# A change to a kernel

A Trainium2 kernel in raw Bass. Each change is traced through the code before it is run; then its result is given, and at the end why.

## The inputs

From the reference program:

~~~python
D_MODEL = 1024
BATCH = 1
SEQ = 1024
DEPTH = 1
DA_HEADS = 4
DA_HALF = 64
DA_VDIM = 2 * DA_HALF
DA_WIDTH = DA_HEADS * DA_VDIM
ROPE_THETA = 500000.0
ROPE_DIM = DA_HALF // 4
QBLK = 128
RET_HEADS = 4
RET_KDIM = 128
RET_VDIM = 128
RET_WIDTH = RET_HEADS * RET_VDIM
RET_THETA = 10000.0
RCHUNK = 128
SPLIT_SIZES = [DA_WIDTH, DA_WIDTH, DA_WIDTH,
               RET_HEADS * RET_KDIM, RET_HEADS * RET_KDIM, RET_WIDTH, RET_WIDTH,
               D_MODEL, D_MODEL]
IN_COLS = sum(SPLIT_SIZES)
N_GROUPS = 4
EXPERTS_PER_GROUP = 8
N_EXPERTS = N_GROUPS * EXPERTS_PER_GROUP
TOP_K = 2
EXPERT_FF = 512
MOE_BLOCK = 128
EPS = 1e-6
kernel_name = "hybrid_diffattn_retention_hiermoe"
_drawn_inputs = setup_inputs
def setup_inputs(seed: int = 0) -> dict:
    key = jax.random.key(seed)
    ks = jax.random.split(key, 24)
    nrm = lambda k, shape, fan: jax.random.normal(k, shape, jnp.float32) * fan ** -0.5
    gain = lambda k, shape: 1.0 + 0.02 * jax.random.normal(k, shape, jnp.float32)
    L = DEPTH
    x = jax.random.normal(ks[0], (BATCH, SEQ, D_MODEL), jnp.float32)
    offsets = jax.random.randint(ks[1], (BATCH, 1), 0, 1024, jnp.int32)
    positions = (offsets + jnp.arange(SEQ, dtype=jnp.int32)[None, :]).astype(jnp.int32)
    return {
        "x": x,
        "positions": positions,
        "norm1_g": gain(ks[2], (L, D_MODEL)),
        "w_in": nrm(ks[3], (L, D_MODEL, IN_COLS), D_MODEL),
        "q_norm_g": gain(ks[4], (L, DA_HALF)),
        "k_norm_g": gain(ks[5], (L, DA_HALF)),
        "lambda_q1": 0.1 * jax.random.normal(ks[6], (L, DA_HALF), jnp.float32),
        "lambda_k1": 0.1 * jax.random.normal(ks[7], (L, DA_HALF), jnp.float32),
        "lambda_q2": 0.1 * jax.random.normal(ks[8], (L, DA_HALF), jnp.float32),
        "lambda_k2": 0.1 * jax.random.normal(ks[9], (L, DA_HALF), jnp.float32),
        "diff_subln_g": gain(ks[10], (L, DA_VDIM)),
        "ret_gn_g": gain(ks[11], (L, RET_WIDTH)),
        "ret_gn_b": 0.02 * jax.random.normal(ks[12], (L, RET_WIDTH), jnp.float32),
        "w_branch_a": nrm(ks[13], (L, DA_WIDTH, D_MODEL), DA_WIDTH),
        "w_branch_b": nrm(ks[14], (L, RET_WIDTH, D_MODEL), RET_WIDTH),
        "w_out": nrm(ks[15], (L, D_MODEL, D_MODEL), D_MODEL),
        "norm2_g": gain(ks[16], (L, D_MODEL)),
        "w_group_router": nrm(ks[17], (L, D_MODEL, N_GROUPS), D_MODEL),
        "b_group_router": 0.01 * jax.random.normal(ks[18], (L, N_GROUPS), jnp.float32),
        "w_expert_router": nrm(ks[19], (L, D_MODEL, N_EXPERTS), D_MODEL),
        "b_expert_router": 0.01 * jax.random.normal(ks[20], (L, N_EXPERTS), jnp.float32),
        "w_gate": nrm(ks[21], (L, N_EXPERTS, D_MODEL, EXPERT_FF), D_MODEL),
        "w_up": nrm(ks[22], (L, N_EXPERTS, D_MODEL, EXPERT_FF), D_MODEL),
        "w_down": nrm(ks[23], (L, N_EXPERTS, EXPERT_FF, D_MODEL), EXPERT_FF),
    }
def setup_inputs(seed=0):
    import zlib
    import numpy as np
    out = dict(_drawn_inputs(seed))
    spreads = {}
    factors = {'q_norm_g': 3.25,
     'k_norm_g': 2.864,
     'lambda_q1': 2.716,
     'lambda_k2': 7.36,
     'diff_subln_g': 9.941,
     'ret_gn_g': 15.885,
     'ret_gn_b': 15.703,
     'b_group_router': 12.827,
     'b_expert_router': 14.238,
     'norm2_g': 4.525}
    for name, (base, spread) in spreads.items():
        noise = np.random.default_rng([zlib.crc32(name.encode()), seed]).standard_normal(out[name].shape)
        drawn = base * np.exp(spread * noise) if base else spread * noise
        out[name] = __import__('jax').numpy.asarray(drawn.astype(out[name].dtype))
    for name, factor in factors.items():
        out[name] = (out[name] * factor).astype(out[name].dtype)
    return out
~~~

## The kernel

This version passes the check below. Parts that the changes do not touch are left out, as marked.

~~~python
from contextlib import ExitStack
import math
import numpy as np
import concourse.bass as bass
from concourse import mybir
ALU = mybir.AluOpType
ACT = mybir.ActivationFunctionType
AX_X = mybir.AxisListType.X
F32 = mybir.dt.float32
F32R = mybir.dt.float32r
I32 = mybir.dt.int32
BF16 = mybir.dt.bfloat16
DS = bass.ds
P = 128
# ... lines 15 to 20 left out
N_EXP = 32
# ... lines 22 to 26 left out
DMA = 16
# ... lines 28 to 31 left out
def expert_at(j):
    return j % N_GROUPS * 8 + j // N_GROUPS
def use_of(e, c):
    if c < 4:
        return max(6 * e - 2, 0) + c
    return min(6 * e + 8, 6 * N_EXP - 2) + c - 4
PIECES = sorted((use_of(e, c), e, c) for e in range(N_EXP) for c in range(6))
assert [q for q, _, _ in PIECES] == list(range(6 * N_EXP))
# ... lines 40 to 82 left out
def decoder_layer(nc, T):
    with ExitStack() as ctx:
# ... lines 85 to 91 left out
        def sb(name, shape, dt=F32, at=None):
            size = int(np.prod(shape[1:])) * mybir.dt.size(dt)
            return nc.alloc_sbuf_tensor_at(name, shape, dt, offset=place(size) if at is None else at)
# ... lines 95 to 98 left out
        KIB = 1024
# ... lines 100 to 119 left out
        R_HT, R_A, R_B, R_OT = place(64 * KIB), place(24 * KIB), place(32 * KIB), place(32 * KIB)
# ... lines 121 to 123 left out
        wA_in = sb("wA_in", [P, N_KD, 384], F32, at=R_A)
        wAL = sb("wAL", [P, N_KD, 384], F32R, at=R_A)
        wAH = sb("wAH", [P, N_KD, 384], F32R, at=R_A + 12 * KIB)
# ... lines 127 to 180 left out
        wC_at = [R_A, R_B]
# ... lines 182 to 196 left out
        x2T = sb("x2T", [P, 2, 4, 128], F32, at=R_A)
        x2_sq = sb("x2_sq", [P, 512], F32, at=R_A + 4 * KIB)
# ... lines 199 to 208 left out
                return nc.alloc_sbuf_tensor_at(name, shape, dt, offset=here)
            return take
        rt = region(oTH_at, oTH_end - 12 * KIB)
        consts_late.append(rt("consts_late", [P, N_CONST - LATE]))
        ssq = rt("ssq", [P, 2, 8])
        ms2 = rt("ms2", [P, 2, 8])
        rstd2 = rt("rstd2", [P, 8])
        gmax = rt("gmax", [P, 8])
        gsc = rt("gsc", [P, 4])
        gtop = rt("gtop", [P, 1])
        gneg = rt("gneg", [P, 4])
        el = rt("el", [P, 4, 8])
        vtop = rt("vtop", [P, 8, 8])
        itop = rt("itop", [P, 8], mybir.dt.uint32)
        eidx = rt("eidx", [P, 8, 2])
        posm = rt("posm", [P, 2, 32])
        pos = rt("pos", [P, 8, 2])
        wsel = rt("wsel", [P, 8, 2])
        gtf = rt("gtf", [P, 8, 2])
        cur_ids = rt("cur_ids", [P, 1], I32)
        cur_ids2 = rt("cur_ids2", [P, 1], I32)
        cur_w = rt("cur_w", [P, 1])
        cur_r = rt("cur_r", [P, 1])
        late_at = oTH_end - 12 * KIB
        before = sb("before", [P, 9, 32], F32R, at=late_at)
        count_masks = sb("count_masks", [P, 256], F32R, at=late_at + 2 * KIB)
        keyid1 = sb("keyid1", [P, 8, 2, 32], F32R, at=late_at + 4 * KIB)
        sorted3 = sb("sorted3", [P, 3, 16, 32], F32, at=late_at + 6 * KIB)
        oh = sorted3[:, 0, :, :].rearrange("p (t c) e -> p t c e", c=2)
# ... lines 238 to 244 stand in the diff
        rs = region(R_WORK + 16 * KIB, R_WORK + 20 * KIB)
        ids_rows = rs("ids_rows", [P, 256], I32)
        ids2_rows = rs("ids2_rows", [P, 256], I32)
        w_rows = rs("w_rows", [P, 256])
        r_rows = rs("r_rows", [P, 256])
        rc = region(merged_at[1] + 16 * KIB, merged_at[1] + 16 * KIB + 1152)
        counts_f = rc("counts_f", [P, 33])
        counts_i = rc("counts_i", [P, 33], I32)
        gdiff = rc("gdiff", [P, 8, 4])
        gexp = rc("gexp", [P, 8, 4])
        gsum = rc("gsum", [P, 8])
        pgrp = rc("pgrp", [P, 8])
        vdiff = rc("vdiff", [P, 8])
        vexp = rc("vexp", [P, 8])
        vden = rc("vden", [P, 8])
        ro = region(merged_at[1], merged_at[1] + 16 * KIB)
        pos_i = ro("pos_i", [P, 16], I32)
        slot_i = ro("slot_i", [P, 16], I32)
        blk_i = ro("blk_i", [P, 16], I32)
        slotf = ro("slotf", [P, 16])
        blkf = ro("blkf", [P, 16])
        key = ro("key", [P, 16])
        pick2 = [ro(f"pick2_{i}", [P, 128], F32R) for i in range(2)]
        keyid = [ro(f"keyid{i}", [P, 2, 256], F32R) for i in range(2)]
        key_w = [ro(f"key_w{i}", [P, 2, 256]) for i in range(2)]
        slot_at = [R_HT, R_HT + 16 * KIB, R_WORK, R_B, R_B + 16 * KIB, R_OT, R_OT + 16 * KIB, merged_at[1],
                   R_HT + 32 * KIB, R_HT + 48 * KIB]
        w_in6 = [sb(f"w_slot{i}", [P, 2048], F32, at=slot_at[i]) for i in range(N_SLOTS)]
# ... lines 273 to 279 stand in the diff
        hid = sb("hid", [P, 512], F32, at=R_A + 14 * KIB)
        hidH = sb("hidH", [P, 4, 128], F32R, at=R_A + 16 * KIB)
        hidL = sb("hidL", [P, 4, 128], F32R, at=R_A + 18 * KIB)
        PROJ = [psum("proj0", [P, 512]), psum("proj1", [P, 512])]
        SC = psum("scores", [P, 2, 1024])
        TB = psum("turned", [P, 512])
        OB = psum("outs", [P, 512])
        x2_dram = nc.dram_tensor("x2_rows", (1024, 1024), F32, kind="Internal").ap()
        out_rows = T["out"][0]
        w_in_v = T["w_in"][0].rearrange("(k p) c -> p k c", p=P)
        wa_v = T["w_branch_a"][0].rearrange("(k p) c -> p k c", p=P)
        wb_v = T["w_branch_b"][0].rearrange("(k p) c -> p k c", p=P)
        wo_v = T["w_out"][0].rearrange("(k p) c -> p k c", p=P)
        x_v = T["x"][0].rearrange("(i p) d -> p i d", p=P)
        out_v = T["out"][0].rearrange("(i p) d -> p i d", p=P)
        x2_v = x2_dram.rearrange("(i p) d -> p i d", p=P)
        wg_v = T["w_gate"][0].rearrange("e (p k) f -> e p (k f)", p=P)
        wu_v = T["w_up"][0].rearrange("e (p k) f -> e p (k f)", p=P)
        wd_v = T["w_down"][0].rearrange("e (p k) n -> e p (k n)", p=P)
        def bank(n):
            if n < 4:
                return SC[:, n // 2, (n % 2) * 512:(n % 2) * 512 + 512]
            return [PROJ[0], PROJ[1], TB, OB][n - 4][:, :]
        def x_bank(i, half):
            return bank(2 * half + (1 if i else 0))
        names = """pos_in late_in g1_in consts_in gains_in small_in x_in0 x_in1 x_in2 x_in3 x_sq_done x_ms_done x_rstd_done
            xn_done xT_done hH_done hL_done lam_step ang_step trig_done
            tables_made
            wA_landed wA_high wA_low wB_landed wB_high wB_low gn_landed t_free projA projB sqA_done
            vA_done ssA_done msA_done rstdA_done gainA_done normA_done ropedA qkTA qkHA scored
            negged exped sums_used probs_done aT1 aT2 pv_done o_sq o_ms o_rstd oN_done
            oTA qkS_done vg_done tanh_done cosB sinB ropedB sg_done qkTB kv_done U_done
            st_done sT_done oB bn_step bn_r onR_done gate_step gated gTB wC_landed0
            wC_landed1 wC_high wC_low oT_high oT_low gates_done ys_done sig_tanh sig_mul merged_step
# ... lines 314 to 320 stand in the diff
        FILL, ROUND = range(0, 3), range(3, 19)
        PREP_C = {3: 0, 5: 1, 6: 2}
        PREP_T = {12: 0, 15: 1, 16: 2, 17: 3}
        PREP = {3: [0, 1], 4: [2], 5: [3, 4], 6: [5], 7: [6, 7]}
        def tile_at(s):
            if s < 0:
                return None, 0, 0
            if s < 2 * N_TILES:
                return "AB"[s // N_TILES], s % N_TILES, s % N_TILES
            return "A", s - 2 * N_TILES, s - N_TILES
        def tiles_of(s, more):
            return [(None, 0, 0) if s - lag >= 2 * N_TILES and not more else tile_at(s - lag) for lag in range(4)]
        def times(eng, h, n):
            return h * n if isinstance(h, int) else eng.snap(h * n)
        def overflow(eng, block_of, first=None):
            most = eng.value_load(counts_i[0:1, 32:33], min_val=0, max_val=1024)
            with eng.If(most > BLOCK):
                if first:
                    first()
                n = eng.alloc_register()
                eng.reg_mov(n, 0)
                with eng.Fori(1, MAX_BLOCKS) as b:
                    with eng.Fori(0, N_EXP) as e:
                        held = eng.value_load(counts_i[0:1, DS(e, 1)], min_val=0, max_val=1024)
                        with eng.If(held > b * BLOCK):
                            block_of(eng.snap(n), e, b)
                            eng.reg_add(n, n, 1)
                        with eng.Else():
                            eng.nop()
                        eng.nop()
# ... lines 351 to 357 left out
        def _(sp):
# ... lines 359 to 412 left out
                if s == 9:
                    load_router()
                    sp.wait_ge(S["gates_done"], 8)
                    sp.dma_start(wD_in[0][:], wo_v[:, :, 0:512]).then_inc(S["wD_landed0"], DMA)
            sp.wait_ge(S["gates_done"], N_UNITS)
            sp.dma_start(consts_late[0][:], T["consts"][:, LATE:]).then_inc(S["late_in"], DMA)
            for j in range(4):
                sp.dma_start(x2[:, 2 * j:2 * j + 2, :], x_v[:, 2 * j:2 * j + 2, :]).then_inc(S[f"x_in{j}"], DMA)
            sp.wait_ge(S["ys_done"], N_UNITS)
            sp.dma_start(wD_in[1][:], wo_v[:, :, 512:1024]).then_inc(S["wD_landed1"], DMA)
            def load_piece(q):
                _, j, c = PIECES[q]
                e = expert_at(j)
                if q >= N_SLOTS:
                    sp.wait_ge(S["w_used"], q - N_SLOTS + 1)
                v, at = ((wg_v, wu_v)[c % 2], c // 2) if c < 4 else (wd_v, c - 4)
                sp.dma_start(w_in6[q % N_SLOTS][:], v[e][:, at * 2048:at * 2048 + 2048]).then_inc(S[f"w_land{q % N_SLOTS}"], DMA)
            sp.wait_ge(S["d_done"], 8)
            load_piece(0)
            load_piece(1)
            def store_x2(i):
                sp.wait_ge(S["x2_done"], 9 + i)
                sp.dma_start(x2_v[:, i, :], x2[:, i, :]).then_inc(S["x2_stored"], DMA)
                sp.dma_start(out_v[:, i, :], x2[:, i, :]).then_inc(S["out_stored"], DMA)
            for i in range(4):
                store_x2(i)
            load_piece(2)
            for i in range(4, N_TILES - 1):
                store_x2(i)
# ... lines 442 to 448 stand in the diff
                    sp.wait_ge(S["out_stored"], N_TILES * DMA)
                load_piece(q)
            sp.wait_ge(S["tables_done"], 2)
            def loads_again(n, e, b):
                sp.wait_ge(S["scattered"], n * DMA + DMA * N_EXP)
                for c in range(4):
                    sp.dma_start(w_in6[c][:], (wg_v, wu_v)[c % 2][e][:, (c // 2) * 2048:(c // 2) * 2048 + 2048]).then_inc(S["v_w"], DMA)
                for c in (4, 5):
                    sp.dma_start(w_in6[c][:], wd_v[e][:, (c - 4) * 2048:(c - 4) * 2048 + 2048]).then_inc(S["v_w"], DMA)
            sp.wait_ge(S["scattered"], DMA * N_EXP)
            overflow(sp, loads_again)
            sp.wait_ge(S["out_stored"], N_TILES * DMA)
        def turn_rows(pe, src_rows, dst, step, n):
            for k in range(n):
                last = pe.transpose(dst[:, k * 128:(k + 1) * 128], src_rows[:, DS(k, 128, step=step)], ident)
            return last
        def gate_up(pe, c, slot):
            for k in range(4):
                kk = (c // 2) * 4 + k
                last = split3(pe, PROJ[c % 2][:, :], (xeH[:, kk, :], xeL[:, kk, :]),
                              (w_high[slot][:, k * 512:(k + 1) * 512], w_low[slot][:, k * 512:(k + 1) * 512]),
                              kk == 0, kk == 7)
            return last
        def down(pe, c, slot):
            for k in range(2):
                kk = (c - 4) * 2 + k
                for half in range(2):
                    lo = k * 1024 + half * 512
                    last = split3(pe, SC[:, 1, half * 512:(half + 1) * 512], (hidH[:, kk, :], hidL[:, kk, :]),
# ... lines 478 to 481 left out
        def _(pe):
# ... lines 483 to 505 left out
            def head_steps(h, steps, more=True):
# ... lines 507 to 537 left out
                for s in steps:
# ... lines 539 to 552 left out
                    if u1 == "A":
# ... lines 554 to 558 left out
                        for t0 in range(0, i1 + 1, 4):
                            t1 = min(t0 + 4, i1 + 1)
                            for q_part, k_part in ((qkTH, qkTH), (qkTH, qkTL), (qkTL, qkTH)):
                                for c in range(2):
                                    r = slice(c * 64, c * 64 + 64)
                                    pe.matmul(SC[:, c, t0 * 128:t1 * 128], q_part[r, 0, :],
# ... lines 565 to 568 left out
                        for c in range(2):
                            last = pe.matmul(SC[:, c, i1 * 128:(i1 + 1) * 128], identB[:, :], causalB[:, :], start=False, stop=True)
# ... lines 571 to 732 left out
                if cnt >= 1:
                    route_half(cnt - 1)
                if cnt >= 10:
                    positions_of(cnt - 10)
                out_proj(cnt, range(5, 8))
                if cnt >= 11:
                    rows_of(cnt - 11)
            turn_half(15)
            route_half(15)
            positions_of(6)
            rows_of(5)
            positions_of(7)
            rows_of(6)
            rows_of(7)
            pe.wait_ge(S["place_step"], 24)
            pe.matmul(bank(2)[:, 0:32], count_masks[:, 128:256], before[:, 8, :], start=True, stop=True).then_inc(S["rows_mm"], 1)
            def weigh_rows():
                pe.wait_ge(S["tables_done"], 1)
                pe.wait_ge(S["route_step"], R_WEIGHTS)
                for t in range(N_TILES):
                    for c in range(2):
                        last = pe.matmul(bank(3)[:, 0:96], pick(t, c).bitcast(F32), sorted3[:, :, 2 * t + c, :],
                                         start=(t == 0 and c == 0), stop=(t == 7 and c == 1))
                last.then_inc(S["rows_mm"], 1)
            def all_tables():
                for q in range(16):
                    pe.wait_ge(S["place_step"], 24 + 5 * q + 5)
                    pe.matmul(bank(2), pick2[q % 2][:, :], keyid[q % 2][:].rearrange("p a b -> p (a b)"), start=(q == 0), stop=(q == 15)
                              ).then_inc(S["rows_mm"], 1)
# ... lines 762 to 768 stand in the diff
                    pe.wait_ge(S["w_lows"], q + 1)
                    if e == 0 and c == 0:
                        pe.wait_ge(S["x0_L"], 1)
                    if c == (2 if e == 0 else 0):
                        pe.wait_ge(S["xeL_done"], e + 1)
                    gate_up(pe, c, q % N_SLOTS).then_inc(S["w_used"], 1)
            def run_down(e):
                pe.wait_ge(S["hidL_done"], e + 1)
                pe.wait_ge(S["y_out"], e + FREE)
                if e == 0:
                    pe.wait_ge(S["rows_weighed"], 3)
                for c in (4, 5):
# ... lines 781 to 787 stand in the diff
                last.then_inc(S[done], 1)
            for e in range(N_EXP):
                pe.wait_ge(S["hid_done"], e)
                run_gate_up(e)
# ... lines 792 to 798 stand in the diff
                pe.wait_ge(S["hid_done"], e + 1)
                turn_rows(pe, hid, TB, 4, 4).then_inc(S["hidT_done"], 1)
# ... lines 801 to 807 stand in the diff
                for c in range(4):
                    gate_up(pe, c, c).then_inc(S["w_used"], 1)
                pe.wait_ge(S["hid_done"], n + (N_EXP + 1))
                turn_rows(pe, hid, TB, 4, 4).then_inc(S["hidT_done"], 1)
                pe.wait_ge(S["hidL_done"], n + (N_EXP + 1))
                for c in (4, 5):
                    down(pe, c, c).then_inc(S["w_used"], 1)
                pe.wait_ge(S["y_out"], n + (N_EXP + 1) + FREE)
            overflow(pe, block_products, all_tables)
        @block.scalar
        def _(act):
            def high(dst, src_, landed, value, done, n=1):
                act.wait_ge(landed, value)
                act.activation(dst, src_, ACT.Copy).then_inc(done, n)
            def high_C(m_value, sub, piece):
                act.wait_ge(S[f"wC_landed{sub}"], m_value)
                act.activation(wCH[sub][:, piece * 8:piece * 8 + 8, :], wC_in[sub][:, piece * 8:piece * 8 + 8, :],
                               ACT.Copy).then_inc(S["wC_high"], 1)
            def high_turned(c, th):
                act.activation(oTH[:, 2 * c:2 * c + 2, :], oT[:, 2 * c:2 * c + 2, th * 512:th * 512 + 512], ACT.Copy
                               ).then_inc(S["oT_high"], 1)
            def head_steps(h, steps, more=True):
                h8, h48, h64 = times(act, h, 8), times(act, h, 48), times(act, h, 64)
                for s in steps:
                    (u0, i0, n0), (u1, i1, n1), (u2, i2, n2), (u3, i3, n3) = tiles_of(s, more)
                    src_bank = PROJ[s % 2]
                    if u1 == "A":
                        act.wait_ge(S["qkTA"], h8 + (n1 + 1) + FREE)
                        act.activation(qkTH[:, 0:i1 + 2:i1 + 1, :], TB[:, 0:256].rearrange("p (a b) -> p a b", a=2), ACT.Copy
                                       ).then_inc(S["qkHA"], 1)
# ... lines 838 to 903 left out
                    if u1 == "A":
                        L = (i1 + 1) * 128
                        act.wait_ge(S["negged"], h8 + (n1 + 1))
                        for c in (1, 0):
                            act.activation(probs[:, c, 0:L], SC[:, c, 0:L], ACT.Exp, bias=negmax[:, c:c + 1],
# ... lines 909 to 981 left out
            for cnt in range(16):
# ... lines 983 to 989 left out
                if cnt in (9, 10):
                    high(w_high[cnt - 9][:], w_in6[cnt - 9][:], S[f"w_land{cnt - 9}"], DMA, S["w_split"])
            def high_piece(q):
                slot = q % N_SLOTS
                act.wait_ge(S[f"w_land{slot}"], DMA * (q // N_SLOTS + 1))
                act.activation(w_high[slot][:], w_in6[slot][:], ACT.Copy).then_inc(S["w_split"], 1)
            def x_scaled(turned, value, ks, count):
                act.wait_ge(S[turned], value)
                if count is not None:
                    act.wait_ge(S["xeL_done"], count)
                for k in ks:
                    act.activation(xs[:, k, :], SC[:, 0, k * 128:(k + 1) * 128], ACT.Copy, scale=g2x[:, k:k + 1]).then_inc(S["xs_done"], 1)
            def x_high(value, count=None):
                x_scaled("xeT_done", value, range(8), count)
                act.wait_ge(S["xs_done"], value * 8)
                act.activation(xeH[:], xs[:], ACT.Copy).then_inc(S["xeH_done"], 1)
            def hid_high(value):
                act.wait_ge(S["hidT_done"], value)
                act.activation(hidH[:].rearrange("p a b -> p (a b)"), TB[:, :], ACT.Copy).then_inc(S["hidH_done"], 1)
            def gate_silu(e):
                act.wait_ge(S["w_used"], use_of(e, 3) + 1)
                act.wait_ge(S["hid_done"], e)
                if e == 0:
                    act.wait_ge(S["rows_weighed"], 3)
                act.activation(silu[:], PROJ[0][:, :], ACT.Silu, scale=r_rows[:, expert_at(e):expert_at(e) + 1]).then_inc(S["silu_done"], 1)
# ... lines 1015 to 1019 left out
            for half, turned, done in ((0, "x0_T", "x0_H"), (1, "xeT_done", "xeH_done")):
# ... lines 1021 to 1023 left out
                act.activation(xeH[:, ks, :], xs[:, ks, :], ACT.Copy).then_inc(S[done], 1)
            for c in (0, 1):
                high_piece(use_of(1, c))
            for e in range(N_EXP):
                gate_silu(e)
                if e + 1 < N_EXP:
# ... lines 1030 to 1034 left out
                if e + 1 < N_EXP:
# ... lines 1036 to 1038 left out
                if e + 2 < N_EXP:
                    high_piece(use_of(e + 2, 0))
            def block_steps(n, e, b):
# ... lines 1042 to 1044 left out
                x_high(n + (N_EXP + 1))
                act.wait_ge(S["w_used"], n * 6 + (6 * N_EXP + 4))
                act.activation(silu[:], PROJ[0][:, :], ACT.Silu, scale=cur_r[:, 0:1]).then_inc(S["silu_done"], 1)
                hid_high(n + (N_EXP + 1))
                act.wait_ge(S["w_used"], n * 6 + (6 * N_EXP + 6))
                act.activation(y[:], SC[:, 1, :], ACT.Copy, scale=cur_w[:, 0:1]).then_inc(S["y_out"], 1)
            act.wait_ge(S["scattered"], DMA * N_EXP)
            overflow(act, block_steps)
        @block.gpsimd
        def _(pool):
# ... lines 1055 to 1081 left out
            def head_steps(h, steps, more=True):
                h8 = times(pool, h, 8)
                for s in steps:
# ... lines 1085 to 1091 left out
                    if u3 == "A":
                        pool.wait_ge(S["o_sq"], h8 + (n3 + 1))
                        pool.wait_ge(S["sums_used"], h * 24 + (3 * n3 + 3))
                        pool.tensor_tensor(rstd_o, ms_o, eps_o[:, i3 % 2:i3 % 2 + 1], ALU.add).then_inc(S["o_ms"], 1)
                        pool.wait_ge(S["o_ms"], h8 + (n3 + 1))
                        pool.tensor_tensor(rstd_o, rstd_o, mhalf[:, 0:1], ALU.pow).then_inc(S["o_rstd"], 1)
                    if u3 == "B":
# ... lines 1099 to 1103 left out
                        pool.tensor_tensor(onR[:], onR[:], gn_rows[:, 1, :], ALU.add).then_inc(S["gate_step"], 1)
# ... lines 1105 to 1108 left out
                    if u0 == "A":
                        pool.wait_ge(S["ssA_done"], h8 + (n0 + 1) + FREE)
                        pool.tensor_scalar(ms_qk, ms_qk, EPS, None, ALU.add).then_inc(S["msA_done"], 1)
                        pool.wait_ge(S["msA_done"], h8 + (n0 + 1))
                        pool.tensor_tensor(rstd_qk, ms_qk, mhalf[:, 0:4], ALU.pow).then_inc(S["rstdA_done"], 1)
                    if h == 0 and s < 5:
                        x_powers([s + 3])
                    if u0 == "B":
                        sin = sin_t[:, i0, 8:72].unsqueeze(1).to_broadcast([P, 2, 64])
                        pool.wait_ge(S["qkS_done"], h8 * 2 + (2 * n0 + 2) + FREE)
                        pool.wait_ge(S["ropedB"], h8 * 2 + 2 * n0 + FREE)
                        pool.tensor_tensor(qkSin[:, 0:4:2, :], qkS[:, 1:4:2, :], sin, ALU.mult).then_inc(S["sinB"], 1)
                        pool.tensor_tensor(qkSin[:, 1:4:2, :], qkS[:, 0:4:2, :], sin, ALU.mult).then_inc(S["sinB"], 1)
                    if u2 == "B":
                        pool.wait_ge(S["bn_step"], h * 24 + (3 * n2 + 3))
                        pool.tensor_tensor(bstat[:, 9:10], bstat[:, 8:9], mhalf[:, 0:1], ALU.pow).then_inc(S["bn_r"], 1)
            head_steps(0, FILL)
            for h in range(N_HEADS - 1):
                head_steps(h, ROUND)
            head_steps(N_HEADS - 1, ROUND, more=False)
            pool.wait_ge(S["router_in"], 6 * DMA)
            pool.tensor_tensor(wr[:], wr[:], g2_cols[:].unsqueeze(2).to_broadcast([P, N_KD, 36]), ALU.mult).then_inc(S["wrg_done"], 1)
            pool.wait_ge(S["n2_sq"], 8)
            pool.tensor_scalar(ms2[:, 0, :], ssq[:, 0, :], EPS, None, ALU.add).then_inc(S["n2_rstd"], 1)
            pool.wait_ge(S["n2_rstd"], 1)
            for i in range(N_TILES):
                pool.wait_ge(S["n2_sq"], 9 + i)
                pool.tensor_tensor(ms2[:, 1, i:i + 1], ms2[:, 0, i:i + 1], ssq[:, 1, i:i + 1], ALU.add).then_inc(S["n2_rstd"], 1)
                pool.wait_ge(S["n2_rstd"], 2 * i + 2)
                pool.tensor_tensor(rstd2[:, i:i + 1], ms2[:, 1, i:i + 1], mhalf[:, 0:1], ALU.pow).then_inc(S["n2_rstd"], 1)
            pool.wait_ge(S["lg_done"], 16)
            pool.memset(xe[0][:], 0.0).then_inc(S["xe_zero"], 1)
            pool.wait_ge(S["xe_zero"], 1)
            pool.wait_ge(S["x2_stored"], N_TILES * DMA)
            pool.wait_ge(S["tables_done"], 1)
# ... lines 1144 to 1171 stand in the diff
                pool.sem_clear(S["idx_copied"])
                pool.sem_clear(S["cur_landed"])
                col = pool.snap(b * N_EXP + e)
                results, back = pool.snap(n + (N_EXP + 1) + FREE), pool.snap(n * DMA + DMA * (N_EXP + 1))
                pool.tensor_copy(cur_ids[:], ids_rows[:, DS(col, 1)]).then_inc(S["idx_copied"], 1)
                pool.tensor_copy(cur_ids2[:], ids2_rows[:, DS(col, 1)]).then_inc(S["idx_copied"], 1)
                pool.tensor_copy(cur_w[:], w_rows[:, DS(col, 1)]).then_inc(S["idx_copied"], 1)
                pool.tensor_copy(cur_r[:], r_rows[:, DS(col, 1)]).then_inc(S["idx_copied"], 1)
                pool.wait_ge(S["idx_copied"], 4)
# ... lines 1181 to 1187 stand in the diff
                pool.indirect_dma_start(out=xe[1][:], out_offset=None, in_=out_rows, in_offset=again,
                                        bounds_check=1023, oob_is_err=False).then_inc(S["cur_landed"], DMA)
                pool.wait_ge(S["cur_landed"], 2 * DMA)
                pool.wait_ge(S["y_out"], results)
                pool.tensor_tensor(y[:], y[:], xe[1][:], ALU.add).then_inc(S["idx_copied"], 1)
                pool.wait_ge(S["idx_copied"], 5)
                pool.indirect_dma_start(out=out_rows, out_offset=first, in_=y[:], in_offset=None,
                                        bounds_check=1023, oob_is_err=False).then_inc(S["scattered"], DMA)
                pool.wait_ge(S["scattered"], back)
            def tables_ready():
                pool.wait_ge(S["scattered"], DMA * N_EXP)
                pool.wait_ge(S["tables_done"], 6)
            overflow(pool, block_moves, tables_ready)
        @block.vector
        def _(dve):
            def low(dst, src_, high_, ready, value, done, n=1):
                dve.wait_ge(ready, value)
                dve.tensor_tensor(dst, src_, high_.bitcast(F32), ALU.subtract).then_inc(done, n)
            def low_C(value, sub, piece):
                dve.wait_ge(S["wC_high"], value)
                r = slice(piece * 8, piece * 8 + 8)
                dve.tensor_tensor(wCL[sub][:, r, :], wC_in[sub][:, r, :], wCH[sub][:, r, :].bitcast(F32), ALU.subtract
                                  ).then_inc(S["wC_low"], 1)
            def low_turned(c, th):
                tok = slice(th * 512, th * 512 + 512)
                dve.wait_ge(S["oT_high"], 4 * th + c + 1)
                dve.tensor_tensor(oTL[:, 2 * c:2 * c + 2, tok], oT[:, 2 * c:2 * c + 2, tok], oTH[:, 2 * c:2 * c + 2, :].bitcast(F32),
                                  ALU.subtract).then_inc(S["oT_low"], 1)
            def head_steps(h, steps, more=True):
                h8, h7, h24 = h * 8, h * 7, h * 24
# ... lines 1218 to 1224 left out
                for s in steps:
# ... lines 1226 to 1242 left out
                    if u0 == "A":
                        dve.wait_ge(S["sqA_done"], h8 + (n0 + 1))
                        dve.tensor_reduce(ms_qk, qkG[:].rearrange("p (g d) -> p g d", g=4), AX_X, ALU.add).then_inc(S["ssA_done"], 1)
                    if u1 == "A":
                        L = (i1 + 1) * 128
                        dve.wait_ge(S["scored"], h8 + (n1 + 1))
                        dve.tensor_reduce(negmax, SC[:, :, 0:L], AX_X, ALU.max, negate=True).then_inc(S["negged"], 1)
# ... lines 1250 to 1257 left out
                    if u2 == "B":
# ... lines 1259 to 1263 left out
                        dve.tensor_scalar(bstat[:, 8:9], bstat[:, 7:8], EPS, None, ALU.add).then_inc(S["bn_step"], 1)
                    if u1 == "B" and i1 < N_TILES - 1:
# ... lines 1266 to 1268 left out
                        else:
                            dve.wait_ge(S["U_done"], h7 + n1 + FREE)
                            dve.scalar_tensor_tensor(U[:, (i1 + 1) % 2, :], U[:, i1 % 2, :], head_c[:, 2:3], bank(2)[:, 0:128],
                                                     ALU.mult, ALU.add).then_inc(S["U_done"], 1)
# ... lines 1273 to 1277 left out
                    if u0 == "A":
# ... lines 1279 to 1293 left out
                        dve.tensor_tensor(x4[:, :, 0:16], x4[:, :, 0:16], rope_sin[:].rearrange("p g u d -> p g (u d)"), ALU.add
# ... lines 1295 to 1304 left out
                    if u0 == "B":
# ... lines 1306 to 1310 left out
                        dve.tensor_tensor(qkR[:, 1:4:2, :], qkCos[:, 1:4:2, :], qkSin[:, 1:4:2, :], ALU.add).then_inc(S["ropedB"], 1)
                        dve.wait_ge(S["tanh_done"], h8 + (n0 + 1) + FREE)
                        dve.scalar_tensor_tensor(sg[:, i0 % 4, :], sg[:, i0 % 4, :], 1.0, vg[:, i0 % 2, 128:256], ALU.add, ALU.mult
# ... lines 1314 to 1333 left out
            def mean_tile(i):
                dve.wait_ge(S["x_sq_done"], i + 1)
                dve.tensor_scalar(x_ms[:, i:i + 1], x_ss[:, i:i + 1], 1.0 / 1024, EPS, ALU.mult, ALU.add
# ... lines 1337 to 1359 left out
            angle(dve.tensor_scalar(turns[:], ang[:], 1.0 / (2 * math.pi), MAGIC, ALU.mult, ALU.add))
            angle(dve.tensor_scalar(turns[:], turns[:], -MAGIC, None, ALU.add))
            for part in TWO_PI:
                angle(dve.scalar_tensor_tensor(ang[:], turns[:], -part, ang[:], ALU.mult, ALU.add))
# ... lines 1364 to 1379 left out
            dve.tensor_reduce(lam_s, lam_prod[:], AX_X, ALU.add).then_inc(S["lam_step"], 1)
            dve.wait_ge(S["lam_step"], 3)
            dve.scalar_tensor_tensor(lam, lam_e[:, 0:1], LAM_INIT, lam_e[:, 1:2], ALU.add, ALU.subtract).then_inc(S["lam_step"], 1)
# ... lines 1383 to 1393 left out
            for s in range(N_UNITS):
# ... lines 1395 to 1410 left out
                for g in range(2):
                    dve.scalar_tensor_tensor(sig[:, g, :], sig[:, g, :], 1.0, bank(b0 + 2 + g), ALU.add, ALU.mult
                                             ).then_inc(S["merged_step"], 1)
                dve.wait_ge(S["merged_step"], 2 * s + 2)
                dve.tensor_tensor(merged[th][:, m, :], sig[:, 0, :], sig[:, 1, :], ALU.add).then_inc(S["sig_mul"], 1)
            def add_residual(n, i):
# ... lines 1417 to 1421 left out
                dve.tensor_tensor(x2[:, i, cols], bank(4 + cnt % 3), x2[:, i, cols], ALU.add).then_inc(S["x2_done"], 1)
# ... lines 1423 to 1444 left out
            def top_group(t):
                dve.wait_ge(S["lg_done"], 9 + t)
                dve.tensor_tensor(logits[:, t, :], OB[:, 36 * t:36 * t + 36], logits[:, t, :], ALU.add).then_inc(S["logit_done"], 1)
                dve.wait_ge(S["logit_done"], t + 2)
                dve.wait_ge(S["n2_rstd"], 2 * t + 3)
                route(dve.scalar_tensor_tensor(logits[:, t, :], logits[:, t, :], rstd2[:, t:t + 1], br[:], ALU.mult, ALU.add))
# ... lines 1451 to 1455 left out
                route(dve.tensor_tensor(el[:], logits[:, t, 4:36].rearrange("p (g e) -> p g e", g=4),
                                      gneg[:].unsqueeze(2).to_broadcast([P, 4, 8]), ALU.add))
            def two_experts(t):
# ... lines 1459 to 1463 left out
                route(dve.tensor_tensor(mask[:, t, :], oh[:, t, 0, :], oh[:, t, 1, :], ALU.add))
                if t == 0:
                    dve.tensor_copy(before[:, 1, :], mask[:, 0, :].bitcast(F32)).then_inc(S["before_done"], 1)
                else:
                    dve.wait_ge(S["before_done"], 2 * t)
                    dve.tensor_tensor(before[:, t + 1, :], before[:, t, :].bitcast(F32), mask[:, t, :].bitcast(F32), ALU.add
# ... lines 1470 to 1472 left out
            def place_rows(t):
                dve.wait_ge(S["pos_mm"], t + 1)
                place(dve.tensor_tensor(posm[:], oh[:, t, :, :], bank(2)[:, 0:32].unsqueeze(1).to_broadcast([P, 2, 32]), ALU.mult))
                place(dve.tensor_reduce(pos[:, t, :], posm[:], AX_X, ALU.add))
# ... lines 1477 to 1479 left out
            def low_piece(q):
                slot = q % N_SLOTS
                dve.wait_ge(S["w_split"], q + 1)
                dve.tensor_tensor(w_low[slot][:], w_in6[slot][:], w_high[slot][:].bitcast(F32), ALU.subtract).then_inc(S["w_lows"], 1)
# ... lines 1484 to 1501 left out
            def row_ids(table, rows, done):
                dve.tensor_scalar(table, rows, float(NO_ROW), None, ALU.add).then_inc(S[done], 1)
            dve.wait_ge(S["rows_mm"], 8)
            row_ids(ids_rows[:, 0:32], bank(3)[:, 0:32], "tables_done")
# ... lines 1506 to 1511 left out
            def weigh():
                dve.wait_ge(S["weight_exps"], 2)
                route(dve.tensor_reduce(gsum[:], gexp[:], AX_X, ALU.add))
                route(dve.reciprocal(pgrp[:], gsum[:]))
                route(dve.tensor_scalar(vden[:], vexp[:], 1.0, None, ALU.add))
# ... lines 1517 to 1531 left out
            def all_tables():
# ... lines 1533 to 1538 left out
                route(dve.scalar_tensor_tensor(key[:], blkf[:], 32.0, eidx[:].rearrange("p t c -> p (t c)"), ALU.mult, ALU.add))
# ... lines 1540 to 1547 left out
                    dve.tensor_scalar(pick2[q % 2][:], const("iota", 0, 128), slotf[:, q:q + 1], None, ALU.is_equal
                                      ).then_inc(S["place_step"], 1)
                    for dst, value in ((keyid[q % 2][:, 0, :], const("token_m", t, t + 1)), (keyid[q % 2][:, 1, :], gtf[:, t, c:c + 1]),
                                       (key_w[q % 2][:, 0, :], wsel[:, t, c:c + 1]), (key_w[q % 2][:, 1, :], rstd2[:, t:t + 1])):
                        dve.tensor_scalar(dst, const("iota"), key[:, q:q + 1], value, ALU.is_equal, ALU.mult).then_inc(S["place_step"], 1)
                dve.wait_ge(S["rows_mm"], 10 + 32)
                row_ids(ids_rows[:], bank(2)[:, 0:256], "tables_done")
                row_ids(ids2_rows[:], bank(2)[:, 256:512], "tables_done")
                dve.tensor_copy(w_rows[:], bank(3)[:, 0:256]).then_inc(S["tables_done"], 1)
                dve.tensor_copy(r_rows[:], bank(3)[:, 256:512]).then_inc(S["tables_done"], 1)
            def x_low(value):
                dve.wait_ge(S["xeH_done"], value)
                dve.tensor_tensor(xeL[:], xs[:], xeH[:].bitcast(F32), ALU.subtract).then_inc(S["xeL_done"], 1)
            def hidden(value):
                dve.wait_ge(S["silu_done"], value)
                dve.tensor_tensor(hid[:], silu[:], PROJ[1][:, :], ALU.mult).then_inc(S["hid_done"], 1)
            def hid_low(value):
                dve.wait_ge(S["hidH_done"], value)
                dve.tensor_tensor(hidL[:].rearrange("p a b -> p (a b)"), TB[:, :],
                                  hidH[:].rearrange("p a b -> p (a b)").bitcast(F32), ALU.subtract).then_inc(S["hidL_done"], 1)
            low_piece(2)
            for half, ready, done in ((0, "x0_H", "x0_L"), (1, "xeH_done", "xeL_done")):
                dve.wait_ge(S[ready], 1)
                ks = slice(4 * half, 4 * half + 4)
                dve.tensor_tensor(xeL[:, ks, :], xs[:, ks, :], xeH[:, ks, :].bitcast(F32), ALU.subtract).then_inc(S[done], 1)
            low_piece(3)
            weigh()
            def rows_out(e):
                dve.wait_ge(S["w_used"], use_of(e, 5) + 1)
                if e:
# ... lines 1578 to 1584 stand in the diff
            for e in range(N_EXP):
                more = e + 1 < N_EXP
                if e == 0:
                    dve.wait_ge(S["rows_mm"], 10)
                    dve.tensor_copy(r_rows[:, 0:32], bank(3)[:, 32:64]).then_inc(S["rows_weighed"], 1)
                    dve.tensor_copy(w_rows[:, 0:32], bank(3)[:, 0:32]).then_inc(S["rows_weighed"], 1)
                    row_ids(ids2_rows[:, 0:32], bank(3)[:, 64:96], "rows_weighed")
                hidden(e + 1)
                if more:
                    if e:
                        low_piece(use_of(e + 1, 0))
                    x_low(e + 2)
                    if e:
                        low_piece(use_of(e + 1, 1))
                if e:
                    rows_out(e - 1)
                hid_low(e + 1)
                if more:
                    low_piece(use_of(e + 1, 2))
                    low_piece(use_of(e + 1, 3))
                low_piece(use_of(e, 4))
                low_piece(use_of(e, 5))
            rows_out(N_EXP - 1)
            def block_lows(n, e, b):
                for c in range(6):
                    dve.wait_ge(S["v_hi"], n * 6 + (c + 1))
                    dve.tensor_tensor(w_low[c][:], w_in6[c][:], w_high[c][:].bitcast(F32), ALU.subtract).then_inc(S["v_lo"], 1)
                x_low(n + (N_EXP + 1))
                hidden(n + (N_EXP + 1))
                hid_low(n + (N_EXP + 1))
            dve.wait_ge(S["scattered"], DMA * N_EXP)
# ... lines 1616 to 1633 left out
~~~

## The check

Each version is built for the chip and then run in the instruction-level simulator with its race detector on. The run must end, and the outputs must be finite and agree with the reference within bounds. A version can fail by a data race, a semaphore race, a deadlock, NaN or inf, wrong values, a read of memory that it has not written, or a refusal by the build. The simulator fills memory that was never written with NaN and refuses most reads of bytes that still belong to an earlier tile.

## Change 1, to the kernel above

~~~diff
--- before.py
+++ after.py
@@ -238,7 +238,7 @@
         mask = sb("mask", [P, 8, 32], F32R, at=late_at + 8 * KIB)
         logits = sb("logits", [P, N_TILES, 36], F32, at=R_A + 6 * KIB)
         picks = sb("picks", [P, 8, 2, 128], F32R, at=R_A + 12 * KIB)
-        xs = sb("xs", [P, 8, 128], F32, at=late_at)
+        xs = sb("xs", [P, 8, 128], F32, at=R_A + 8 * KIB)
         y = sb("y", [P, 1024], F32, at=late_at + 4 * KIB)
         def pick(t, c):
             return picks[:, t, c, :]
@@ -273,7 +273,7 @@
         w_low = [sb(f"w_low{i}", [P, 2048], F32R, at=slot_at[i]) for i in range(N_SLOTS)]
         w_high = [sb(f"w_high{i}", [P, 2048], F32R, at=slot_at[i] + 8 * KIB) for i in range(N_SLOTS)]
         xe = [sb("xe0", [P, 1024], F32, at=R_A), sb("xe1", [P, 1024], F32, at=R_A + 20 * KIB),
-              sb("xe2", [P, 1024], F32, at=late_at + 8 * KIB)]
+              sb("xe2", [P, 1024], F32, at=late_at + 8 * KIB), sb("xe3", [P, 1024], F32, at=late_at)]
         xeH = sb("xeH", [P, 8, 128], F32R, at=R_A + 4 * KIB)
         xeL = sb("xeL", [P, 8, 128], F32R, at=R_A + 8 * KIB)
         silu = sb("silu", [P, 512], F32, at=R_A + 12 * KIB)
@@ -314,7 +314,7 @@
             wD_landed0 wD_landed1 wD_high wD_low mH mL d_done x2_done router_in wrg_done n2_sq n2_rstd x2T_done x2T_out lg_done logit_done masks_out
             route_step place_step before_done pos_mm rows_mm
             weight_exps x0_T x0_H x0_L tables_done w_land0 w_land1 w_land2 w_land3 w_land4 w_land5 w_land6 w_land7 w_land8 w_land9 w_used
-            w_split w_lows idx_copied xe_landed xeT_done xeH_done xeL_done silu_done hid_done hidT_done
+            w_split w_lows idx_copied xe_landed0 xe_landed1 xe_landed2 xe_landed3 xeT_done xeH_done xeL_done silu_done hid_done hidT_done
             hidH_done hidL_done y_out scattered x2_stored out_stored again_landed0 again_landed1 xs_done cur_landed rows_weighed head_consts xe_zero v_w v_hi v_lo""".split()
         S = {n: sem(n) for n in names}
         block = ctx.enter_context(nc.Block())
@@ -442,7 +442,7 @@
             sp.wait_ge(S["d_done"], 16)
             load_piece(3)
             store_x2(N_TILES - 1)
-            sp.wait_ge(S["xe_landed"], DMA)
+            sp.wait_ge(S["xe_landed0"], DMA)
             for q in range(4, 6 * N_EXP):
                 if q == 8:
                     sp.wait_ge(S["x2_stored"], N_TILES * DMA)
@@ -762,7 +762,7 @@
                     pe.matmul(bank(3), pick2[q % 2][:, :].bitcast(F32), key_w[q % 2][:].rearrange("p a b -> p (a b)"), start=(q == 0), stop=(q == 15)
                               ).then_inc(S["rows_mm"], 1)
             def turn_x(j):
-                turn_rows(pe, xe[j % 3], SC[:, 0, :], 8, 8).then_inc(S["xeT_done"], 1)
+                turn_rows(pe, xe[j % 4], SC[:, 0, :], 8, 8).then_inc(S["xeT_done"], 1)
             def run_gate_up(e):
                 for c in range(4):
                     q = use_of(e, c)
@@ -781,7 +781,7 @@
                     q = use_of(e, c)
                     pe.wait_ge(S["w_lows"], q + 1)
                     down(pe, c, q % N_SLOTS).then_inc(S["w_used"], 1)
-            pe.wait_ge(S["xe_landed"], DMA)
+            pe.wait_ge(S["xe_landed0"], DMA)
             for half, done in ((0, "x0_T"), (1, "xeT_done")):
                 for k in range(4 * half, 4 * half + 4):
                     last = pe.transpose(SC[:, 0, k * 128:(k + 1) * 128], xe[0][:, DS(k, 128, step=8)], ident)
@@ -792,7 +792,7 @@
                 if e == 0:
                     weigh_rows()
                 if e + 1 < N_EXP:
-                    pe.wait_ge(S["xe_landed"], (e + 2) * DMA)
+                    pe.wait_ge(S[f"xe_landed{(e + 1) % 4}"], ((e + 1) // 4 + 1) * DMA)
                     turn_x(e + 1)
                 if e:
                     run_down(e - 1)
@@ -801,7 +801,7 @@
             run_down(N_EXP - 1)
             pe.wait_ge(S["y_out"], N_EXP + FREE)
             def block_products(n, e, b):
-                pe.wait_ge(S["xe_landed"], n * DMA + DMA * (N_EXP + 1))
+                pe.wait_ge(S["xe_landed0"], n * DMA + DMA * (N_EXP // 4 + 1))
                 turn_x(0)
                 pe.wait_ge(S["xeL_done"], n + (N_EXP + 1))
                 pe.wait_ge(S["v_lo"], n * 6 + 6)
@@ -1144,28 +1144,27 @@
             def ids_of(table, j):
                 return bass.IndirectOffsetOnAxis(ap=table[:, expert_at(j):expert_at(j) + 1], axis=0)
             def gather_rows(j):
-                pool.indirect_dma_start(out=xe[j % 3][:], out_offset=None, in_=x2_dram, in_offset=ids_of(ids_rows, j),
-                                        bounds_check=1023, oob_is_err=False).then_inc(S["xe_landed"], DMA)
+                pool.indirect_dma_start(out=xe[j % 4][:], out_offset=None, in_=x2_dram, in_offset=ids_of(ids_rows, j),
+                                        bounds_check=1023, oob_is_err=False).then_inc(S[f"xe_landed{j % 4}"], DMA)
             def gather_again(j):
                 pool.wait_ge(S["xeT_done"], j + 1)
                 pool.wait_ge(S["scattered"], DMA * (j - N_GROUPS + 1))
-                pool.indirect_dma_start(out=xe[j % 3][:], out_offset=None, in_=out_rows, in_offset=ids_of(ids2_rows, j),
+                pool.indirect_dma_start(out=xe[j % 4][:], out_offset=None, in_=out_rows, in_offset=ids_of(ids2_rows, j),
                                         bounds_check=1023, oob_is_err=False).then_inc(S[f"again_landed{j % 2}"], DMA)
             def scatter_rows(j):
                 pool.wait_ge(S["y_out"], j + 1 + FREE)
                 pool.indirect_dma_start(out=out_rows, out_offset=ids_of(ids_rows, j), in_=y[:], in_offset=None,
                                         bounds_check=1023, oob_is_err=False).then_inc(S["scattered"], DMA)
             gather_rows(0)
-            pool.wait_ge(S["xe_landed"], DMA)
             gather_rows(1)
+            gather_rows(2)
             pool.wait_ge(S["rows_weighed"], 3)
-            pool.wait_ge(S["xe_landed"], 2 * DMA)
-            gather_rows(2)
+            gather_rows(3)
             pool.wait_ge(S["out_stored"], N_TILES * DMA)
             for r in range(1, N_EXP + 1):
                 scatter_rows(r - 1)
-                if r + 2 < N_EXP:
-                    gather_rows(r + 2)
+                if r + 3 < N_EXP:
+                    gather_rows(r + 3)
                 if N_GROUPS <= r + 1 < N_EXP:
                     gather_again(r + 1)
             def block_moves(n, e, b):
@@ -1181,7 +1180,7 @@
                 first = bass.IndirectOffsetOnAxis(ap=cur_ids[:, 0:1], axis=0)
                 again = bass.IndirectOffsetOnAxis(ap=cur_ids2[:, 0:1], axis=0)
                 pool.indirect_dma_start(out=xe[0][:], out_offset=None, in_=x2_dram, in_offset=first,
-                                        bounds_check=1023, oob_is_err=False).then_inc(S["xe_landed"], DMA)
+                                        bounds_check=1023, oob_is_err=False).then_inc(S["xe_landed0"], DMA)
                 pool.indirect_dma_start(out=xe[1][:], out_offset=None, in_=x2_dram, in_offset=first,
                                         bounds_check=1023, oob_is_err=False).then_inc(S["cur_landed"], DMA)
                 pool.wait_ge(S["cur_landed"], DMA)
@@ -1578,7 +1577,7 @@
                     dve.wait_ge(S["scattered"], DMA * e)
                 if e >= N_GROUPS:
                     dve.wait_ge(S[f"again_landed{e % 2}"], DMA * ((e - N_GROUPS) // 2 + 1))
-                dve.scalar_tensor_tensor(y[:], SC[:, 1, :], w_rows[:, expert_at(e):expert_at(e) + 1], xe[e % 3][:], ALU.mult, ALU.add
+                dve.scalar_tensor_tensor(y[:], SC[:, 1, :], w_rows[:, expert_at(e):expert_at(e) + 1], xe[e % 4][:], ALU.mult, ALU.add
                                          ).then_inc(S["y_out"], 1)
             for c in (0, 1):
                 low_piece(use_of(1, c))
~~~

### Trace

1. Hunks in diff order.
   - `xs` moves from `late_at` to `R_A + 8 KiB` (4 KiB).
   - A fourth buffer `xe3` is added at `late_at` (4 KiB).
   - Semaphore `xe_landed` becomes `xe_landed0..3`.
   - SP waits on `xe_landed0` before pieces 4 onward.
   - `turn_x` indexes `xe[j % 4]`.
   - PE's first wait and its per-expert waits use the split semaphores.
   - `block_products` waits for `n*16 + 16*9` on `xe_landed0`.
   - Pool: `gather_rows` and `gather_again` use `j % 4`. The start-up becomes gathers 0, 1, 2, then the `rows_weighed` wait, then gather 3. Two `xe_landed` waits are gone, and the loop gathers `r + 3`.
   - `block_moves` increments `xe_landed0`.
   - `rows_out` reads `xe[e % 4]`.

2. Address of `xs`. It spans R_A+8..12 KiB, and so does `xeL` ([P,8,128] F32R, 4 KiB). Is the alias harmful? `x_low` runs `tensor_tensor(xeL[:], xs[:], xeH...)`, with input and output at identical addresses and steps, so each element is read before its own replacement. That is an exact in-place update, not a shifted overlap.

3. Can ACT write `xs` for expert e+1 while PE still reads `xeL` of e? ACT waits for `xeT_done`, value e+2. PE issues `turn_x(e + 1)` after `run_gate_up(e)`, and the Trainium skill's page "TensorE: Matmul & The Clock Gate" states that matmuls start and end in program order. For e=0, `turn_x(1)` follows all four `gate_up` pieces and `weigh_rows`. For e=15, `xeT_done` 17 follows `gate_up` of 15. For e=30, `xeT_done` 32 follows `gate_up` of 30. DVE's reading of `xs` for e ended before PE passed its `xeL_done` wait of e+1. The first expert's halves touch 8..10 and 10..12 KiB separately. This alias closes.

4. Other tenants of R_A+8..12: `logits` is 8*36*4 = 1152 bytes from 6 KiB, ending near 7.1 KiB; `picks` takes 12..20 KiB; `x2T` and `x2_sq` end at 6 KiB. The printed lines show nothing else there in this phase. Some definitions are left out, and no guess is made about them.

5. Address of `xe3`: late_at..+4 KiB. It covers `before` (1152 bytes) and `count_masks` (1 KiB from +2 KiB). Their last printed reader is the PE matmul `count_masks[:, 128:256], before[:, 8, :]`, which makes `rows_mm` 9. `gather_rows(3)` follows `pool.wait_ge(S["rows_weighed"], 3)`, and DVE makes those increments after `rows_mm` 10. Both tables are dead by then, so the new buffer is safe at its first write.

6. Start-up order on Pool. Previously `gather_rows(2)` came after `rows_weighed` 3. Now the sequence is `wait x2_stored`, `wait tables_done 1`, then gathers 0, 1 and 2 with no wait between them. Which bytes does gather 2 write? `xe2` is at late_at+8..12 KiB. `sorted3` is [P,3,16,32] F32 at late_at+6 KiB, so each plane is 16*32*4 = 2048 bytes: plane 0 (`oh`) is 6..8, plane 1 is 8..10, plane 2 is 10..12. `xe2` therefore covers planes 1 and 2 exactly.

7. Who still uses those planes? PE's `weigh_rows` reads `sorted3[:, :, 2 * t + c, :]`, all three planes, for t 0..7 and c 0..1. It waits for `tables_done` 1 and for `route_step` R_WEIGHTS, and stands after `run_gate_up(0)`. That gate-up needs `x0_L` and `xeL_done` 1, which come from gather 0 itself. So the read comes well after the point where Pool may issue gather 2.

8. Does any remaining wait order the two? Pool's `tables_done` 1 comes from `row_ids(ids_rows[:, 0:32], ...)` on DVE, which precedes `low_piece(2)`, the `xeL` halves, `low_piece(3)` and `weigh()`. `x2_stored` and `xe_zero` are older still. `weigh_rows` has no wait on `xe_landed2`; that wait (e=1, value 16) comes after it on PE. Nothing runs from the PE reads to the DMA or from the DMA to the reads. The only such edge was PE `rows_mm` 10, then DVE `rows_weighed`, then Pool, and gather 2 has now left it.

9. The body of `weigh` that stores into `sorted3` is partly left out, so its write is not counted on. The PE read alone is enough. If the DMA lands before a later fill of the planes, expert 2's rows are damaged; if after, the weights, r values and second ids are. Either way the accesses conflict. `mask` at +8..9 KiB is also under `xe2`, but its readers precede `rows_mm` 9. Whether `tables_done` 1 already covers them turns on left-out lines.

10. Remaining counts. Slot s receives experts s, s+4, ..., eight in all. PE waits ((e+1)//4+1)*16: e+1=1 gives `xe_landed1` 16, e+1=16 gives `xe_landed0` 80, e+1=31 gives `xe_landed3` 128. `block_products` at n=0 waits for 144 = 16*9, which matches eight gathers plus one.

11. Slot reuse. At r=1, gather 4 writes `xe0` after `scatter_rows(0)` waited for `y_out`, which follows `rows_out(0)`. At r=14, gather 17 writes `xe1` after `rows_out(13)`. At r=28, gather 31 writes `xe3` after `rows_out(27)`. Gather 4 cannot mix with gather 0 on `xe_landed0`, since PE consumed the first long before. `gather_again(4)` at r=3 waits for `xeT_done` 5, and `turn_x(4)` needs only `run_down(2)` and earlier work, so no cycle forms.

12. Weighing. The split semaphores, the four-slot rotation and the `xs` alias hold. Gather 2, hoisted above the `rows_weighed` wait, writes late_at+8..12 KiB while `weigh_rows` has yet to read `sorted3` planes 1 and 2 there. The missing order is present on every schedule, so a data race on SBUF should be reported first; wrong values would only be its consequence.

Verdict before the run: it fails with a data race (chance of passing: 4 in 100).

### Result

The version failed with a data race.

~~~text
RaceCondition: Single-core race (core 0)
WRITE(sorted3_152) without proper synchronization with prior op WRITE(xe2_215) that updates xe_landed2 to 16, but this WRITE only waited on xe_landed2 >= 0. The prior op is SDMA packets on SWDGE queue 0 (qPoolDynamic) engines 0,1,2,3,4,5,6,7,8,9,10,11,12,13,14,15 (#2 on engine 0).
Prior Instruction I-12687 :  PL DMACopy out=[dt.float32@xe2_215_set:[[1024, 128], [1, 1024]]] in=[dt.float32@x2_rows_set:[[1024, 1024], [1, 1024]], dt.int32@ids_rows_158_set+16:[[256, 128], [1, 1]], R[Pool_val_1023_12685]] queue=qPoolDynamic mode=Copy oob_is_err=False cce_op=AluOpType.bypass single_packet=False ant_dge_precooked=False  update:S[xe_landed2]+=16
Current Instruction I-15495 : DVE TensorTensor wait:S[route_step]>=104 out=[dt.float32@sorted3_152_set+1024:[[1536, 128], [1, 512]]] in=[dt.float32@sorted3_152_set:[[1536, 128], [1, 512]], dt.float32@gtf_144_set:[[16, 128], [1, 16], [0, 32]]] op=AluOpType.mult  update:S[route_step]++1
~~~

## Trying a fix

Step 8 found this: gather 2 lost its `rows_weighed` edge. The message's `xe_landed2` DMA into `xe2` meets the DVE multiply writing `sorted3` at element 1024, plane 2, the fill step 9 left uncounted. Gather 2 must again follow `rows_weighed` 3, which covers fill and PE read.

~~~diff
--- before.py
+++ after.py
@@ -1158,6 +1158,6 @@
             gather_rows(0)
             gather_rows(1)
+            pool.wait_ge(S["rows_weighed"], 3)
             gather_rows(2)
-            pool.wait_ge(S["rows_weighed"], 3)
             gather_rows(3)
             pool.wait_ge(S["out_stored"], N_TILES * DMA)
~~~

`rows_weighed` follows `rows_mm` 10, hence PE's last `sorted3` read and the DVE fills it waited for. PE needs gather 2 only in the e=1 pass, so no cycle forms. Counts and buffers stay the same. Remaining risks are other tenants of `R_A + 8 * KIB` in left-out lines, and stale bytes in `xe3` rows that no id names: those must be finite, which is likely from the earlier `oTH` data. Passing is likely. Chance of passing: 86 in 100.

The patched version passed the check.

The run confirms the order in the simulator, not on a chip. It is a cure, since the wait again holds the DMA back. The hoist of gather 2 is given up; gather 1 without a wait, the four slots and gather 3 after the wait stay, none tested alone. The `oTH` data in `xe3` was a guess. By step 5, `before` and `count_masks` cover 2176 of the 4096 bytes of `xe3` in each partition, so the stale bytes are not all from `oTH`. No other place needs mending.

## Why change 1 failed

A DMA that reuses the bytes of a table must be ordered after the last write and the last read of them on every engine; the Trainium skill, in "DMA: Bandwidth & Descriptors", leaves ordering to semaphores. Before the change the wait on `rows_weighed` stood ahead of gather 2. On a chip the code has no such order either: with the gather first, expert 2's rows would be overwritten before `turn_x(2)`.

The trace in hindsight. Steps 6 to 8 decided it: plane arithmetic, then gather 2 issued before `rows_weighed`. The trace relied on the PE read; the message names a DVE write, which step 9 left open because those lines are not printed. The missing edge is the same.

Step 11 is false in "`turn_x(4)` needs only `run_down(2)` and earlier work": at e=3 PE issues `turn_x(4)` before `run_down(2)`, so the last one ahead of it is `run_down(1)`. The absence of a cycle stands.

Step 9 is false in counting "the weights" among the damage. `weigh_rows` sends plane 0 to columns 0 to 31 of `bank(3)`, which become `w_rows`, and `xe2` does not cover plane 0. Only the r values (plane 1) and the second ids (plane 2) are exposed.

Step 4 left open which other tenants the left-out lines might place there. The pass of the patched version settles the doubts on the `xs` alias, `xe3`, the split semaphores and the four-slot rotation for the simulator only.

To carry over. When a gather into a buffer overlaid on routing tables is moved ahead of a wait, add up the bytes shared and check that the remaining waits still cover the last write and last read of those tables on every engine.
